# A change to a kernel

A Trainium2 kernel in Tile. Each change is traced through the code before it is run; then its result is given, and at the end why.

## The inputs

From the reference program:

~~~python
D_MODEL = 1024
BATCH = 1
SEQ = 256
DEPTH = 2
GRID_W = 64
CTX_LEN = 256
N_EVEN = (DEPTH + 1) // 2
N_ODD = DEPTH // 2
EPS = 1e-6
ROPE_BASE = 10000.0
CHUNK = 128
Q_BLOCK = 128
RET_HEADS = 8
RET_DK = 64
RET_DV = 64
RET_WIDTH = RET_HEADS * RET_DV
SSD_HEADS = 8
SSD_HEADDIM = 64
SSD_INNER = SSD_HEADS * SSD_HEADDIM
SSD_GROUPS = 2
SSD_STATE = 128
SSD_CONV = 5
CONV_CH = SSD_INNER + 2 * SSD_GROUPS * SSD_STATE
IN0_SPLITS = [RET_WIDTH, 2 * RET_WIDTH, 3 * RET_WIDTH, 4 * RET_WIDTH, 4 * RET_WIDTH + SSD_INNER, 4 * RET_WIDTH + SSD_INNER + CONV_CH]
IN0_WIDTH = 4 * RET_WIDTH + SSD_INNER + CONV_CH + 2 * SSD_HEADS
MIX0_WIDTH = RET_WIDTH + SSD_INNER
MLA_HEADS = 16
QK_NOPE = 64
QK_ROPE = 32
V_HEAD = 64
KV_RANK = 256
Q_RANK = 768
IN1_WIDTH = Q_RANK + KV_RANK + QK_ROPE
MLA_WIDTH = MLA_HEADS * V_HEAD
_FF_CEIL = -(-8 * D_MODEL // 3)
D_FF = -(-_FF_CEIL // 256) * 256
kernel_name = 'hybrid_retention_ssd_mla_prefix_dit'
~~~

The reference program's inputs, by name, type and shape:

~~~text
x: float32 [1, 256, 1024]
c: float32 [1, 1024]
ctx: float32 [1, 256, 1024]
c_ctx: float32 [1024]
w_ada: float32 [2, 1024, 6144]
b_ada: float32 [2, 6144]
w_ffn_gate: float32 [2, 1024, 2816]
w_ffn_up: float32 [2, 1024, 2816]
w_ffn_down: float32 [2, 2816, 1024]
ret_ssd_w_in: float32 [1, 1024, 3600]
ssd_conv_w: float32 [1, 5, 1024]
ssd_conv_b: float32 [1, 1024]
ssd_dt_bias: float32 [1, 2, 8]
ssd_a_log: float32 [1, 2, 8]
ssd_d: float32 [1, 8]
ssd_norm_w: float32 [1, 512]
ret_decay_logit: float32 [1, 2, 8]
ret_gn_w: float32 [1, 512]
ret_ssd_w_out: float32 [1, 1024, 1024]
mla_w_in: float32 [1, 1024, 1056]
mla_q_norm_w: float32 [1, 768]
mla_w_uq: float32 [1, 768, 1536]
mla_kv_norm_w: float32 [1, 256]
mla_w_ukv: float32 [1, 256, 2048]
mla_w_out: float32 [1, 1024, 1024]
final_norm_w: float32 [1024]
~~~

## The kernel

This version passes the check below. Parts that the changes do not touch are left out, as marked.

~~~python
from contextlib import ExitStack
from collections import deque
import numpy as np
import concourse.bass as bass
import concourse.tile as tile
from concourse import mybir
from concourse._compat import with_exitstack
F32 = mybir.dt.float32
F32R = mybir.dt.float32r
I32 = mybir.dt.int32
AF = mybir.ActivationFunctionType
ALU = mybir.AluOpType
AX = mybir.AxisListType
PSUM = bass.MemoryType.PSUM
EPS = 1e-6
NHEAP = 75
LA = 4
LD = 2
PVD = 1
F1 = 3
AS = 1
F2 = 6
MS = {mybir.EngineType.PE}
NRAW = 4
CTX = (0, 256)
LAT = (256, 512)
PC, PBA, PCW, PCB, PGN, PSN, PD, PDT, PAL, PDL, PQN, PKN, PFN = 0, 16, 112, 152, 160, 164, 168, 172, 188, 204, 220, 226, 228
PID, PS2, PS8 = 236, 364, 366
NPRM = 374
CPM, CPR, CEB, CLO = 0, 128, 256, 258
NCST = 386
MAGIC = 0x5F3759DF
class Feed:
    def __init__(self, nc, rawp, tile):
        self.nc, self.rawp, self.tile = nc, rawp, tile
        self.loads, self.units = [], []
        self.raw, self.parts = {}, {}
        self.nl = self.ns = self.nu = 0
        self.last = {}
    def add(self, ap, parts):
        li, c = len(self.loads), 0
        self.loads.append((ap, sum(parts)))
        for n in parts:
            self.last[li] = len(self.units)
            self.units.append((li, c, n))
            c += n
    def load_to(self, li):
        while self.nl <= min(li, len(self.loads) - 1):
            ap, n = self.loads[self.nl]
            t = self.rawp.tile([128, 2112], F32, tag="raw", name="raw")
            self.nc.sync.dma_start(out=t[:, 0:n], in_=ap)
            self.raw[self.nl] = t
            self.nl += 1
    def split_to(self, u, eng=None):
        while self.ns <= min(u, len(self.units) - 1):
# ... lines 56 to 58 left out
            hi, lo = self.tile("wh", F32R), self.tile("wl", F32R)
# ... lines 60 to 66 left out
    def get(self, la):
        u = self.nu
        self.nu += 1
        self.split_to(u + la)
        return self.parts.pop(u)
@with_exitstack
def hybrid_kernel(ctx, tc, xin, prm_in, cst_in, ph_in, wad0, wadr, wad, wv, win0, win, wo0, wgu, wdn, wi1, wukv, wuq, wo1, out, dbg=None):
    nc = tc.nc
    PE, DVE, ACT, POOL = nc.tensor, nc.vector, nc.scalar, nc.gpsimd
    dbg = dbg or {}
    CSE, GSE = DVE, DVE
    cpool = ctx.enter_context(tc.tile_pool(name="cpool", bufs=1))
    small = ctx.enter_context(tc.tile_pool(name="small", bufs=24))
    rawp = ctx.enter_context(tc.tile_pool(name="rawp", bufs=NRAW))
    heap = ctx.enter_context(tc.tile_pool(name="heap", bufs=NHEAP))
    dram = ctx.enter_context(tc.tile_pool(name="dram", bufs=1, space=bass.MemoryType.DRAM))
    psp = ctx.enter_context(tc.tile_pool(name="psp", bufs=8, space=PSUM))
    def T(nm, dt=F32):
        return heap.tile([128, 528], dt, tag="t", name=nm)[:, 0:512]
    def B(nm):
        return psp.tile([128, 512], F32, tag="b", name=nm)
    def S(nm, n=96, dt=F32):
        return small.tile([128, 96], dt, tag="s", name=nm)[:, 0:n]
    def dump(name, src, rows=128):
        if name in dbg:
            nc.sync.dma_start(out=dbg[name], in_=src)
    prm = cpool.tile([128, NPRM], F32, tag="prm", name="prm")
    cst = cpool.tile([128, NCST], F32, tag="cst", name="cst")
    ones = cpool.tile([128, 128], F32, tag="ones", name="ones")
    ident = prm[:, PID:PID + 128]
    feed = Feed(nc, rawp, lambda nm, dt: heap.tile([128, 528], dt, tag="t", name=nm))
# ... lines 98 to 106 left out
    def add_ffn(i):
        for half in range(2):
            for m in range(11):
                feed.add(wgu[i, half * 11 + m], K8 * 2)
            for m in range(8):
                feed.add(wdn[i, half * 8 + m], [512, 512, 384])
# ... lines 113 to 122 left out
    add_ffn(1)
    def split(x, nm, cols=(0, 512)):
        c0, c1 = cols
        hi, lo = T(nm + "h", F32R), T(nm + "l", F32R)
        ACT.copy(hi[:, c0:c1], x[:, c0:c1])
        DVE.tensor_tensor(lo[:, c0:c1], x[:, c0:c1], hi[:, c0:c1].bitcast(F32), op=ALU.subtract)
        return hi, lo
    def mm3(ps, wh, wl, xh, xl, first, last):
        PE.matmul(ps, wh, xh, start=first, stop=False)
        PE.matmul(ps, wh, xl, start=False, stop=False)
        PE.matmul(ps, wl, xh, start=False, stop=last)
    def gemm(x, nk, cols=(0, 512)):
        c0, c1 = cols
        ps = B("g")
        for k in range(nk):
            if k % 4 == 0:
                wh, wl = feed.get(LA)
            xh, xl = x[k]
            w = slice((k % 4) * 128, (k % 4 + 1) * 128)
            mm3(ps[:, c0:c1], wh[:, w], wl[:, w], xh[:, c0:c1], xl[:, c0:c1], k == 0, k == nk - 1)
        return ps
    def gemm_group(x, nk, n_t, cols=(0, 512), on_k=None):
        cols = cols if isinstance(cols, list) else [cols] * n_t
        w = [[feed.get(0) for _ in range((nk + 3) // 4)] for _ in range(n_t)]
        pss = [B("g") for _ in range(n_t)]
        for k in range(nk):
            if on_k:
                on_k(k)
            if k == nk - 1:
                feed.split_to(feed.nu - 1 + LA)
            xh, xl = x[k]
            s = slice((k % 4) * 128, (k % 4 + 1) * 128)
            for n, ps in enumerate(pss):
                c0, c1 = cols[n]
                wh, wl = w[n][k // 4]
                mm3(ps[:, c0:c1], wh[:, s], wl[:, s], xh[:, c0:c1], xl[:, c0:c1], k == 0, k == nk - 1)
        return pss
    def rsqrt(x, n):
        i = S("ri", n, I32)
        DVE.tensor_scalar(out=i, in0=x.bitcast(I32), scalar1=1, scalar2=None, op0=ALU.logical_shift_right)
        r = S("rj", n, I32)
        DVE.tensor_scalar(out=r, in0=i, scalar1=-1, scalar2=MAGIC, op0=ALU.mult, op1=ALU.add)
        r = r.bitcast(F32)
        for a, b, c in ((0.5, None, -1.5), (0.375 ** 0.5, -1.25 / 0.375 ** 0.5, 1.875)):
            t, r2 = S("rt", n), S("rr", n)
            DVE.scalar_tensor_tensor(out=t, in0=r, scalar=a if b else -a, in1=r, op0=ALU.mult, op1=ALU.mult)
            DVE.tensor_tensor(t, t, x, op=ALU.mult)
            if b:
                DVE.scalar_tensor_tensor(out=t, in0=t, scalar=b, in1=t, op0=ALU.add, op1=ALU.mult)
            DVE.scalar_tensor_tensor(out=r2, in0=t, scalar=abs(c), in1=r, op0=ALU.add, op1=ALU.mult)
            r = r2
        return r
    def softplus(x, n):
        na, e, d, s, z, t, m = (S("sp%d" % i, n) for i in range(7))
        DVE.scalar_tensor_tensor(out=na, in0=x, scalar=-1.0, in1=x, op0=ALU.mult, op1=ALU.min)
        ACT.activation(e, na, AF.Exp)
        DVE.tensor_scalar(out=d, in0=e, scalar1=2.0, scalar2=None, op0=ALU.add)
        DVE.reciprocal(d, d)
        DVE.tensor_tensor(s, e, d, op=ALU.mult)
        DVE.tensor_tensor(z, s, s, op=ALU.mult)
        DVE.tensor_scalar(out=t, in0=z, scalar1=1.0 / 15, scalar2=None, op0=ALU.mult)
        for c in (13, 11, 9, 7, 5, 3):
            DVE.scalar_tensor_tensor(out=t, in0=t, scalar=1.0 / c, in1=z, op0=ALU.add, op1=ALU.mult)
        DVE.scalar_tensor_tensor(out=t, in0=t, scalar=1.0, in1=s, op0=ALU.add, op1=ALU.mult)
        DVE.tensor_scalar(out=m, in0=x, scalar1=0.0, scalar2=None, op0=ALU.max)
        r = S("spr", n)
        DVE.scalar_tensor_tensor(out=r, in0=t, scalar=2.0, in1=m, op0=ALU.mult, op1=ALU.add)
        return r
    def bcast_rows(r, nch):
        ps = B("rb")
        for c in range(nch):
            PE.matmul(ps[:, c * 128:(c + 1) * 128], r[:, c:c + 1].to_broadcast([128, 128]), ident, start=True, stop=True)
        return ps
    def rstd(sumsqs, chunks, n):
        ps = B("st")
        nch = len(chunks)
        ms = None
        for i, q in enumerate(sumsqs):
            o = i * nch
            for j, c in enumerate(chunks):
                PE.matmul(ps[:, o + j:o + j + 1], q[:, c * 128:(c + 1) * 128], ones[:, 0:1], start=True, stop=True)
            m = S("ms", nch)
            if ms is None:
                DVE.tensor_scalar(out=m, in0=ps[:, o:o + nch], scalar1=1.0 / n, scalar2=EPS, op0=ALU.mult, op1=ALU.add)
            else:
                DVE.scalar_tensor_tensor(out=m, in0=ps[:, o:o + nch], scalar=1.0 / n, in1=ms, op0=ALU.mult, op1=ALU.add)
            ms = m
        return bcast_rows(rsqrt(ms, nch), nch)
    class SumSq:
        def __init__(self, cols):
            self.cols, self.acc = cols, []
        def add(self, x, last=False):
            c0, c1 = self.cols
            q = T("sq")
            ACT.activation(q[:, c0:c1], x[:, c0:c1], AF.Square)
            if last or not self.acc:
                self.acc.append(q)
            else:
                POOL.tensor_tensor(self.acc[0][:, c0:c1], self.acc[0][:, c0:c1], q[:, c0:c1], op=ALU.add)
    mod = [cpool.tile([128, 48, 2], F32, tag="mod%d" % l, name="mod%d" % l) for l in range(2)]
    badj = cpool.tile([128, 2, 48], F32, tag="badj", name="badj")
    csil = cpool.tile([128, 8, 32], F32, tag="csil", name="csil")
    piece_in, piece_ps = {}, {}
    def piece_load(k):
        piece_in[k] = [T("pc") for _ in range(4)]
        for g in range(4):
            nc.sync.dma_start(out=piece_in[k][g], in_=wad0[k, g])
    def piece_mm(k):
        t = piece_in.pop(k)
        ps = piece_ps[k] = B("ad")
        for i in range(2):
            for g in range(4):
                PE.matmul(ps[32 * g:32 * g + 32, 0:256], csil[:, 2 * g + i, :], t[g][:, i * 256:i * 256 + 256], start=(i == 0), stop=(i == 1), tile_position=(0, 32 * g))
    def piece_sel(k):
        ev = T("adev")
        ACT.copy(ev[:, 0:256], piece_ps.pop(k)[:, 0:256])
        p2 = B("ad2")
        for b in range(2):
            PE.matmul(p2[:, 2 * b:2 * b + 2], ev[:, b * 128:(b + 1) * 128], prm[:, PS2:PS2 + 2], start=True, stop=True)
        m = mod[0][:, 0:16, :].rearrange("p (s k) r -> p s k r", s=2)[:, :, k, :]
        bb = badj[:, 0, 0:16].rearrange("p (s k) -> p s k", s=2)[:, :, k:k + 1]
        DVE.tensor_tensor(m, p2[:, 0:4].rearrange("p (s r) -> p s r", s=2), bb.to_broadcast([128, 2, 2]), op=ALU.add)
# ... lines 245 to 247 left out
    def ada_load(n=1):
        for _ in range(n):
# ... lines 250 to 252 left out
            if i < 16 or i >= 32:
                r = rawp.tile([128, 2112], F32, tag="raw", name="ar")
# ... lines 255 to 264 left out
        ps = B("ad")
# ... lines 266 to 288 left out
    def ada_all():
        for i in range(5):
            yield from ada_gen(i)
            ada_done[0] = i + 1
    ada_it = ada_all()
    def ada_step(n=1):
        for _ in range(n):
            next(ada_it, None)
    def ada_until(i):
        while ada_done[0] < i:
            if next(ada_it, "end") == "end":
                break
    def modulate(h, rb, l, shift, scale, parts, x):
        c0, c1 = parts[0][0], parts[-1][1]
        def on_k(k):
            u, a, hi, lo = T("nu"), T("na"), T("xh", F32R), T("xl", F32R)
            DVE.tensor_tensor(u[:, c0:c1], h[k][:, c0:c1], rb[:, 0:c1 - c0], op=ALU.mult)
            for p, q, r in parts:
                sc, sh = mod[l][:, scale * 8 + k, r:r + 1], mod[l][:, shift * 8 + k, r:r + 1]
                ACT.activation(hi[:, p:q], u[:, p:q], AF.Identity, bias=sh, scale=sc)
                DVE.tensor_scalar(out=a[:, p:q], in0=u[:, p:q], scalar1=sc, scalar2=sh, op0=ALU.mult, op1=ALU.add)
            DVE.tensor_tensor(lo[:, c0:c1], a[:, c0:c1], hi[:, c0:c1].bitcast(F32), op=ALU.subtract)
            x.append((hi, lo))
        return on_k
    BOTH = [(0, 256, 1), (256, 512, 0)]
    LATP = [(256, 512, 0)]
# ... lines 315 to 325 left out
    cc = prm[:, PC:PC + 16]
    th = S("th", 16)
    ACT.activation(th, cc, AF.Tanh, scale=0.5)
    DVE.tensor_scalar(out=th, in0=th, scalar1=0.5, scalar2=0.5, op0=ALU.mult, op1=ALU.add)
# ... lines 330 to 332 left out
        DVE.tensor_scalar(out=badj[:, :, o:o + 8], in0=badj[:, :, o:o + 8], scalar1=1.0, scalar2=None, op0=ALU.add)
    with tc.manual_schedule(engines=MS):
        sps = [B("st") for _ in range(4)]
        acc = [None, None]
        NS = 2
# ... lines 338 to 353 left out
        ms = S("ms", 4)
# ... lines 355 to 360 left out
        rb = bcast_rows(r, 4)
        piece_sel(0)
        rs = T("rs")
        ACT.copy(rs, rb)
        DVE.tensor_tensor(h[0], h[0], rb, op=ALU.mult)
        rb = None
        for k in range(1, 8):
            POOL.tensor_tensor(h[k], h[k], rs, op=ALU.mult)
    x0 = []
    def on_k(k):
        a, hi, lo = T("na"), T("xh", F32R), T("xl", F32R)
        for p, q, r in BOTH:
            sc, sh = mod[0][:, 8 + k, r:r + 1], mod[0][:, k, r:r + 1]
            ACT.activation(hi[:, p:q], h[k][:, p:q], AF.Identity, bias=sh, scale=sc)
            DVE.tensor_scalar(out=a[:, p:q], in0=h[k][:, p:q], scalar1=sc, scalar2=sh, op0=ALU.mult, op1=ALU.add)
        DVE.tensor_tensor(lo, a, hi.bitcast(F32), op=ALU.subtract)
        x0.append((hi, lo))
    gps = [B("g") for _ in range(6)]
    def group_mm(k):
        xh, xl = x0[k]
        w = [feed.get(2) for _ in range(2)]
        for n, ps in enumerate(gps):
            wh, wl = w[n // 3]
            sl = slice((n % 3) * 128, (n % 3 + 1) * 128)
            mm3(ps, wh[:, sl], wl[:, sl], xh, xl, k == 0, k == 7)
# ... lines 386 to 409 left out
    la_r = cpool.tile([128, 16], F32, tag="lar", name="la_r")
    nd = S("nd", 16)
    DVE.tensor_scalar(out=nd, in0=prm[:, PDL:PDL + 16], scalar1=-1.0, scalar2=None, op0=ALU.mult)
    spd = softplus(nd, 16)
    DVE.tensor_scalar(out=la_r, in0=spd, scalar1=-1.0, scalar2=None, op0=ALU.mult)
    na = cpool.tile([128, 16], F32, tag="na", name="na")
    ACT.activation(na, prm[:, PAL:PAL + 16], AF.Exp)
    DVE.tensor_scalar(out=na, in0=na, scalar1=-1.0, scalar2=None, op0=ALU.mult)
    def silu(u, eng):
        t = T("th")
        ACT.activation(t, u, AF.Tanh)
        if eng is DVE:
            DVE.scalar_tensor_tensor(out=u, in0=t, scalar=1.0, in1=u, op0=ALU.add, op1=ALU.mult)
        else:
            ACT.activation(t, t, AF.Copy, bias=1.0)
            eng.tensor_tensor(u, u, t, op=ALU.mult)
    chalf = cpool.tile([128, 48], F32, tag="chalf", name="chalf")
    DVE.tensor_scalar(out=chalf, in0=prm[:, PCW:PCW + 48], scalar1=0.5, scalar2=None, op0=ALU.mult)
    def conv(m, src, eng=None):
        eng = eng or DVE
        acc = T("cv")
        w = lambda d: chalf[:, 5 * m + d:5 * m + d + 1]
        ACT.activation(acc, src, AF.Identity, bias=chalf[:, 40 + m:41 + m], scale=w(2))
        a3 = acc.rearrange("p (s t) -> p s t", s=2)
        p3 = src.rearrange("p (s t) -> p s t", s=2)
        for d in (0, 1, 3, 4):
            o = d - 2
            lo, hi = max(0, -o), 256 - max(0, o)
            eng.scalar_tensor_tensor(out=a3[:, :, lo:hi], in0=p3[:, :, lo + o:hi + o], scalar=w(d), in1=a3[:, :, lo:hi], op0=ALU.mult, op1=ALU.add)
        return acc
    vc = [T("vc") for _ in range(4)]
    dtr = S("dtr", 64).rearrange("p (c n) -> p c n", c=4)
    wvp = [feed.get(0) for _ in range(8)]
    xbc = []
    for c in range(4):
# ... lines 445 to 457 left out
        for hf in range(2):
# ... lines 459 to 463 left out
            DVE.tensor_tensor(vc[c][:, hf * 256:(hf + 1) * 256].rearrange("p (n d) -> p n d", n=4), v3,
                              sm.unsqueeze(2).to_broadcast([128, 4, 64]), op=ALU.add)
            DVE.tensor_tensor(dtr[:, c, hf * 8:hf * 8 + 8], ps[:, 256:264], prm[:, PDT + hf * 8:PDT + hf * 8 + 8], op=ALU.add)
    wvp = vps = ps = None
    for c in range(4):
        dump("vc%d" % c, vc[c])
    dump("x0h", x0[0][0].bitcast(F32))
    tri = T("tri")
    nc.sync.dma_start(out=tri, in_=ph_in[0])
    rop = T("rop")
    nc.sync.dma_start(out=rop, in_=ph_in[1])
    efc, ebc = T("ef"), T("eb")
    nc.sync.dma_start(out=efc, in_=ph_in[2])
    nc.sync.dma_start(out=ebc, in_=ph_in[3])
    spt = softplus(dtr.rearrange("p c n -> p (c n)"), 64)
    dt = cpool.tile([128, 4, 16], F32, tag="dt", name="dt")
    DVE.tensor_copy(dt, spt.rearrange("p (c n) -> p c n", c=4))
    la = cpool.tile([128, 4, 16], F32, tag="la", name="la")
    DVE.tensor_tensor(la, dt, na.unsqueeze(1).to_broadcast([128, 4, 16]), op=ALU.mult)
    ddt = cpool.tile([128, 4, 8], F32, tag="ddt", name="ddt")
    DVE.tensor_tensor(ddt, dt[:, :, 0:8], dt[:, :, 8:16], op=ALU.subtract)
    cum = cpool.tile([128, 4, 16], F32, tag="cum", name="cum")
    tot = cpool.tile([128, 4, 16], F32, tag="tot", name="tot")
    wj = cpool.tile([128, 4, 16], F32, tag="wj", name="wj")
    etot = cpool.tile([128, 4, 16], F32, tag="etot", name="etot")
    cumd = dram.tile([24, 512], F32, tag="cumd", name="cumd")
    wfar = cpool.tile([128, 16], F32, tag="wfar", name="wfar")
# ... lines 491 to 508 left out
        DVE.tensor_scalar(out=cx[0:8, 128:256], in0=cumr[0:8, 384:512], scalar1=cumr[0:8, 383:384], scalar2=None, op0=ALU.add)
        DVE.tensor_scalar(out=cx[32:40, 256:384], in0=cumr[32:40, 256:384], scalar1=cumr[32:40, 384:385], scalar2=None, op0=ALU.add)
# ... lines 511 to 514 left out
        DVE.tensor_tensor(wj, tot, cum, op=ALU.subtract)
        ACT.activation(wj, wj, AF.Exp)
        DVE.tensor_tensor(wj, wj, dt, op=ALU.mult)
# ... lines 518 to 538 left out
    xst = []
    def xs_transpose():
        for c in range(4):
            ps = B("tp")
            for m in range(4):
                PE.transpose(ps[:, m * 128:(m + 1) * 128], xbc[m][:, c * 128:(c + 1) * 128], ident)
            t = T("xst")
            ACT.copy(t, ps)
            xst.append(t)
            yield
    yssd = []
    xm = [None] * 8
    raw = {}
    ysp = [None]
    def ssd_scores(g):
        bm, cm = xbc[4 + g], xbc[6 + g]
        res = []
        for parts in (((0, 0, 512),), ((1, 0, 512),), ((2, 256, 512), (3, 256, 512))):
            ps = B("sc")
            o = 0
            for j, i0, i1 in parts:
                PE.matmul(ps[:, o:o + i1 - i0], bm[:, j * 128:(j + 1) * 128], cm[:, i0:i1], start=True, stop=True)
                o += i1 - i0
            t = T("sc")
            ACT.copy(t, ps)
            res.append(t)
        xbc[4 + g] = xbc[6 + g] = None
        return res
    bcs = {}
    def bc_load(hd):
        for d in range(3):
            bcs[hd, d] = T("bc")
            nc.sync.dma_start(out=bcs[hd, d], in_=cumd[8 * d + hd:8 * d + hd + 1, :].to_broadcast([128, 512]))
    def ssd_mask(hd, sc):
        if hd < 7:
            bc_load(hd + 1)
        u = [bcs.pop((hd, d)) for d in range(3)]
        M, sel = T("M"), T("sel")
        v4 = lambda t: t.rearrange("p (c i) -> p c i", c=4)
        v22 = lambda t: t.rearrange("p (a b i) -> p a b i", a=2, b=2)
        POOL.tensor_tensor(v4(M), v4(u[0]), cum[:, :, hd:hd + 1].to_broadcast([128, 4, 128]), op=ALU.subtract)
        for c in range(4):
            cc = slice(c * 128, (c + 1) * 128)
            DVE.scalar_tensor_tensor(out=M[:, cc], in0=u[1][:, cc], scalar=cum[:, c, 8 + hd:9 + hd], in1=M[:, cc], op0=ALU.subtract, op1=ALU.min)
            POOL.tensor_scalar(out=sel[:, cc], in0=cst[:, CLO:CLO + 128], scalar1=ddt[:, c, hd:hd + 1], scalar2=dt[:, c, 8 + hd:9 + hd], op0=ALU.mult, op1=ALU.add)
        ACT.activation(M, M, AF.Exp)
        DVE.tensor_tensor(M, M, sel, op=ALU.mult)
        two = sel
        ACT.activation(u[2], u[2], AF.Exp)
        ACT.activation(v22(u[0])[:, :, 1, :], v22(u[0])[:, :, 1, :], AF.Exp)
        ACT.activation(v22(u[1])[:, :, 0, :], v22(u[1])[:, :, 0, :], AF.Exp)
        far = ((wfar[:, hd:hd + 1], wj[:, 0, 8 + hd:9 + hd]), (wj[:, 1, hd:hd + 1], wfar[:, 8 + hd:9 + hd]))
        blk = lambda t, c: t[:, c * 128:(c + 1) * 128]
        am = [T("am") for _ in range(3)]
        a = [am[0], am[1], am[2][:, 0:256], am[2][:, 256:512]]
        for j in range(2):
            i = 1 - j
            DVE.tensor_tensor(blk(a[j], j), blk(sc[j], j), blk(M, j), op=ALU.mult)
            DVE.scalar_tensor_tensor(out=blk(a[j], i), in0=blk(sc[j], i), scalar=wj[:, j, 8 * j + hd:8 * j + hd + 1], in1=blk(u[j], i), op0=ALU.mult, op1=ALU.mult)
            tw = two[:, 256 * j:256 * j + 256]
            POOL.tensor_scalar(out=tw, in0=u[2][:, 0:256], scalar1=far[j][0], scalar2=None, op0=ALU.mult)
            DVE.scalar_tensor_tensor(out=tw, in0=u[2][:, 256:512], scalar=far[j][1], in1=tw, op0=ALU.mult, op1=ALU.add)
            DVE.tensor_tensor(a[j][:, 256:512], sc[j][:, 256:512], tw, op=ALU.mult)
        for j in (2, 3):
            i = 5 - j
            o, oi, d = (j - 2) * 128, (i - 2) * 128, j - 2
            s2 = sc[2][:, d * 256:(d + 1) * 256]
            DVE.tensor_tensor(a[j][:, o:o + 128], s2[:, o:o + 128], blk(M, j), op=ALU.mult)
            DVE.scalar_tensor_tensor(out=a[j][:, oi:oi + 128], in0=s2[:, oi:oi + 128], scalar=wj[:, j, 8 * d + hd:8 * d + hd + 1], in1=blk(u[d], i), op0=ALU.mult, op1=ALU.mult)
        return a
    def pv(ps, hds, v, a):
        for j in range(4):
            i0 = 0 if j < 2 else 256
            for n, hd in enumerate(hds):
                PE.matmul(ps[64 * n:64 * n + 64, i0:512], v[j][:, hd * 64:hd * 64 + 64], a[n][j],
                          start=(j == 0), stop=(j == 3), tile_position=(0, 64 * n))
    def ssd_gen():
        bc_load(0)
        sc = ssd_scores(0)
        yield
        yield from xs_transpose()
        a = {}
        def heads(p):
            ps = B("ys")
            pv(ps, (2 * p, 2 * p + 1), xst, (a.pop(2 * p), a.pop(2 * p + 1)))
            y = xbc[p]
            DVE.scalar_tensor_tensor(out=y, in0=xbc[p], scalar=prm[:, PD + p:PD + p + 1], in1=ps, op0=ALU.mult, op1=ALU.add)
            yssd.append(y)
        for hd in range(8):
            if hd == 4:
                sc = ssd_scores(1)
            a[hd] = ssd_mask(hd, sc)
            yield
            if hd % 2 == PVD % 2 and hd >= PVD:
                heads(len(yssd))
                yield
        for p in range(len(yssd), 4):
            heads(p)
            yield
    def rope(ps, scale):
        t = T("qk")
        ACT.activation(t, ps, AF.Copy, scale=scale)
        return t
    def rope2(t):
        tl = t[:, 256:512]
        ps = B("pm")
        PE.matmul(ps[:, 0:256], cst[:, CPR:CPR + 128], tl, start=True, stop=True)
        r = T("rt")
        DVE.tensor_tensor(r[:, 0:256], ps[:, 0:256], rop[:, 256:512], op=ALU.mult)
        POOL.tensor_tensor(tl, tl, rop[:, 0:256], op=ALU.mult)
        DVE.tensor_tensor(tl, tl, r[:, 0:256], op=ALU.add)
    H2 = (slice(0, 64), slice(64, 128))
    def lay(p):
        t = raw.pop(("k", p))
        ks = [T("ks", F32R) for _ in range(2)]
        for n in range(2):
            a, b = H2[n], H2[1 - n]
            ACT.copy(ks[n][a, :], t[a, :])
            DVE.tensor_tensor(ks[n][b, :], t[a, :], ks[n][a, :].bitcast(F32), op=ALU.subtract)
        t = raw.pop(("q", p))
        qd = [T("qd", F32R) for _ in range(2)]
        ql = T("ql", F32R)
        for n in range(2):
            a, b = H2[n], H2[1 - n]
            ACT.copy(qd[n][a, :], t[a, :])
            POOL.tensor_copy(qd[n][b, :], t[a, :])
            DVE.tensor_tensor(ql[a, :], t[a, :], qd[n][a, :].bitcast(F32), op=ALU.subtract)
        return ks, qd, ql
    yret = {}
    def ret_masks(hd):
        f, b = T("mf"), T("mb")
        ACT.activation(f, efc, AF.Exp, scale=la_r[:, hd:hd + 1])
        ACT.activation(b, ebc, AF.Exp, scale=la_r[:, 8 + hd:9 + hd])
        POOL.affine_select(out=f[:, 0:128], in_=f[:, 0:128], compare_op=ALU.is_ge, fill=0.0, base=0, pattern=[[1, 128]], channel_multiplier=-1)
        POOL.affine_select(out=b[:, 128:256], in_=b[:, 128:256], compare_op=ALU.is_gt, fill=0.0, base=0, pattern=[[-1, 128]], channel_multiplier=1)
        f2 = f.rearrange("p (a b i) -> p a b i", a=2, b=2)
        b2 = b.rearrange("p (a b i) -> p a b i", a=2, b=2)
        POOL.tensor_tensor(f2[:, :, 0, :], f2[:, :, 0, :], b2[:, :, 1, :], op=ALU.add)
        POOL.tensor_tensor(f[:, 384:512], f[:, 384:512], b[:, 0:128], op=ALU.add)
        POOL.tensor_tensor(b[:, 256:384], b[:, 256:384], f[:, 128:256], op=ALU.add)
        POOL.tensor_copy(b2[:, :, 1, :], f2[:, :, 0, :])
        return f, b
    def ret_gen():
        for p in range(4):
            mk = [ret_masks(2 * p), ret_masks(2 * p + 1)]
            yield
            while ("k", p) not in raw:
                yield
            ks, qd, ql = lay(p)
            yield
            yps = B("yr")
            def scores(j):
                i0 = 0 if j < 2 else 256
                w = 512 - i0
                am = []
                for n in range(2):
                    ps = B("rs")
                    s = slice(j * 128, (j + 1) * 128)
                    PE.matmul(ps[:, 0:w], ks[n][:, s], qd[n][:, i0:512], start=True, stop=False)
                    PE.matmul(ps[:, 0:w], ks[n][H2[n], s], ql[H2[n], i0:512], start=False, stop=True)
                    f, b = mk[n]
                    a = T("ra")
                    DVE.tensor_tensor(a[:, 0:w], ps[:, 0:w], (f, b, f, b)[j][:, 0:w], op=ALU.mult)
                    am.append(a)
                return am
            am = scores(0)
            for j in range(4):
                i0 = 0 if j < 2 else 256
                w = 512 - i0
                nx = scores(j + 1) if j < 3 else None
                for n in range(2):
                    hd = 2 * p + n
                    PE.matmul(yps[H2[n], i0:512], vc[j][:, hd * 64:hd * 64 + 64], am[n][:, 0:w], start=(j == 0), stop=(j == 3), tile_position=(0, 64 * n))
                am = nx
                yield
            y, q = T("yr"), T("yq")
            ACT.copy(y, yps)
            ACT.activation(q, yps, AF.Square)
            ks = qd = ql = mk = yps = None
            yield
            ps = B("gn")
            for c in range(4):
                PE.matmul(ps[:, 2 * c:2 * c + 2], q[:, c * 128:(c + 1) * 128], cst[:, CEB:CEB + 2], start=True, stop=True)
            ms = S("ms", 8)
            DVE.tensor_scalar(out=ms, in0=ps[:, 0:8], scalar1=1.0 / 64, scalar2=EPS, op0=ALU.mult, op1=ALU.add)
            r = rsqrt(ms, 8)
            re = T("re")
            DVE.tensor_copy(re.rearrange("p (n d) -> p n d", n=8), r.unsqueeze(2).to_broadcast([128, 8, 64]))
            q = ps = None
            yield
            rb = B("rb")
            for c in range(4):
                PE.matmul(rb[:, c * 128:(c + 1) * 128], re[:, c * 128:(c + 1) * 128], ident, start=True, stop=True)
            DVE.scalar_tensor_tensor(out=y, in0=y, scalar=prm[:, PGN + p:PGN + p + 1], in1=rb, op0=ALU.mult, op1=ALU.mult)
            re = rb = None
            yret[p] = y
            yield
    side = deque([ssd_gen(), ret_gen()])
    def fill(n):
        while n > 0 and side:
            try:
                next(side[0])
                n -= 1
            except StopIteration:
                side.popleft()
    def gate():
        ps = gemm(x0, 8)
        t = T("zg")
        ACT.activation(t, ps, AF.Copy, scale=0.5)
        silu(t, GSE)
        return t
    for p in range(4):
        for key, scale in (("q", 1.0), ("k", 0.125)):
            t = rope(gemm(x0, 8), scale)
            fill(F1)
            rope2(t)
            raw[key, p] = t
            ada_step(AS)
    rop = t = None
    sss = SumSq((0, 512))
    zg = {}
    def gated():
        for p in list(zg):
            if p in yret:
                y = yret.pop(p)
                DVE.tensor_tensor(y, y, zg.pop(p), op=ALU.mult)
                xm[4 + p] = split(y, "m")
    for m in range(8):
        t = gate()
        if m < 4:
            while len(yssd) <= m:
                fill(1)
            y = yssd[m]
            DVE.tensor_tensor(y, y, t, op=ALU.mult)
            sss.add(y, last=(m == 3))
        else:
            zg[m - 4] = t
        if m == 3:
            rs = rstd(sss.acc, [0, 1, 2, 3], 512)
            for p in range(4):
                DVE.scalar_tensor_tensor(out=yssd[p], in0=yssd[p], scalar=prm[:, PSN + p:PSN + p + 1], in1=rs, op0=ALU.mult, op1=ALU.mult)
                xm[p] = split(yssd[p], "m")
            rs = yssd = sss = None
        t = None
        fill(F2)
        gated()
        ada_step(2 - AS)
    fill(1000)
    gated()
    x0 = vc = xst = xbc = zg = yret = None
    efc = ebc = None
    ada_until(1)
    h = []
    for k in range(8):
        t = T("h")
        nc.sync.dma_start(out=t, in_=xin[k])
        h.append(t)
    def residual(k, ps, l, gate, parts):
        for a, b, r in parts:
            DVE.scalar_tensor_tensor(out=h[k][:, a:b], in0=ps[:, a:b], scalar=mod[l][:, gate * 8 + k, r:r + 1], in1=h[k][:, a:b], op0=ALU.mult, op1=ALU.add)
    def project(x, l, gate, parts, tick=lambda: None):
        cols = (parts[0][0], parts[-1][1])
        ss = SumSq(cols)
        k = 0
        pss = gemm_group(x, 8, 4, cols)
        for k in range(8):
            ps = pss[k] if k < 4 else gemm(x, 8, cols)
            residual(k, ps, l, gate, parts)
            ss.add(h[k], last=(k == 7))
            tick()
        return ss
    def ffn(l, ss, parts, started=lambda: None, tick=lambda: None):
        cols = (parts[0][0], parts[-1][1])
        c0, c1 = cols
        chunks = list(range(c0 // 128, c1 // 128))
        rb = rstd(ss.acc, chunks, 1024)
        x = []
        on_k = modulate(h, rb, l, 3, 4, parts, x)
        so = SumSq(cols)
        for half in range(2):
            hid = []
            pre = None
            for m in range(11):
                if half == 0 and m < 2:
                    if m == 0:
                        pre = gemm_group(x, 8, 4, cols, on_k=on_k)
                    pg, pu = pre[2 * m], pre[2 * m + 1]
                else:
                    pre = None
                    pg = gemm(x, 8, cols)
                    pu = gemm(x, 8, cols)
                sg = T("sg")
                ACT.activation(sg[:, c0:c1], pg[:, c0:c1], AF.Silu)
                DVE.tensor_tensor(sg[:, c0:c1], sg[:, c0:c1], pu[:, c0:c1], op=ALU.mult)
                hid.append(split(sg, "hd", cols))
                if half == 0 and m == 1:
                    started()
            if half == 1:
                x = None
            for k in range(8):
                ps = gemm(hid, 11, cols)
                residual(k, ps, l, 5, parts)
                if half == 1:
                    so.add(h[k], last=(k == 7))
                if half == 1:
                    tick()
            hid = None
        return so
    ss = project(xm, 0, 2, BOTH, tick=ada_load)
    xm = None
    dump("h1", h[1])
    ada_until(2)
    ss = ffn(0, ss, BOTH, started=lambda: ada_until(3), tick=ada_load)
    dump("h2", h[1])
    rb = rstd(ss.acc, [0, 1, 2, 3], 1024)
    x1 = []
    on_k = modulate(h, rb, 1, 0, 1, BOTH, x1)
# ... lines 856 to 858 left out
    pss = gemm_group(x1, 8, 7, cols=[(0, 512)] * 3 + [LAT] * 4, on_k=on_k)
# ... lines 860 to 869 left out
    def rope_mla(t, o):
        ps = B("pm")
        tl = t[:, o:o + 256]
        PE.matmul(ps[:, 0:256], cst[:, CPM:CPM + 128], tl, start=True, stop=True)
        r = T("rr")
        DVE.tensor_tensor(r[:, 0:256], ps[:, 0:256], mS, op=ALU.mult)
        DVE.tensor_tensor(tl, tl, mC, op=ALU.mult)
        DVE.tensor_tensor(tl, tl, r[:, 0:256], op=ALU.add)
# ... lines 878 to 882 left out
        ps = pss[3 + m] if m < 4 else gemm(x1, 8, LAT)
        t = T("cq")
        ACT.copy(t[:, 256:512], ps[:, 256:512])
        ssq.add(ps, last=(m == 5))
# ... lines 887 to 895 left out
    SC = float(96.0 ** -0.5)
# ... lines 897 to 900 left out
    def dmar(o, i):
        nc.sync.dma_start(out=o.bitcast(F32), in_=i.bitcast(F32))
    def place_k(p, ps):
        for n in range(2):
            kH[2 * p + n], kL[2 * p + n] = T("kH", F32R), T("kL", F32R)
            hi, lo, s = kH[2 * p + n], kL[2 * p + n], ps[H2[n], :]
            ACT.copy(hi[0:64, :], s)
            DVE.tensor_tensor(lo[0:64, :], s, hi[0:64, :].bitcast(F32), op=ALU.subtract)
            dmar(hi[64:96, :], kpeh[0:32, :])
            dmar(lo[64:96, :], kpel[0:32, :])
    def place_v(c, u, ps):
        v = T("va")
        ACT.copy(v, ps)
        va[c, u] = v
    def place_q(p, ps):
        qH[p], qL[p] = T("qH", F32R), T("qL", F32R)
        for n in range(2):
            o = slice(256 * n, 256 * n + 256)
            s = ps[H2[n], 256:512]
            ACT.copy(qH[p][0:64, o], s)
            DVE.tensor_tensor(qL[p][0:64, o], s, qH[p][0:64, o].bitcast(F32), op=ALU.subtract)
            g = (2 * p + n) % 4
            dmar(qH[p][64:96, o], qpe[p // 2][0][32 * g:32 * g + 32, 0:256])
            dmar(qL[p][64:96, o], qpe[p // 2][1][32 * g:32 * g + 32, 0:256])
# ... lines 925 to 961 left out
    def scores(hd):
        p, o = hd // 2, (hd % 2) * 256
        P = []
# ... lines 965 to 977 left out
    def turn(P, pt):
        for qt in range(2):
            ps = B("tp")
            for c in range(4):
                PE.transpose(ps[:, c * 128:(c + 1) * 128], P[qt][:, c * 128:(c + 1) * 128], ident)
            o = pt.rearrange("p (c q) -> p c q", c=4)[:, :, qt * 128:(qt + 1) * 128]
            (ACT.copy if qt == 0 else DVE.tensor_copy)(o, ps.rearrange("p (c q) -> p c q", c=4))
    def attend(p, pt):
        ps = B("ya")
        for c in range(4):
            for n in range(2):
                hd = 2 * p + n
                PE.matmul(ps[H2[n], 0:256], va[c, hd // 8][:, (hd % 8) * 64:(hd % 8) * 64 + 64], pt[:, n * 1024 + c * 256:n * 1024 + c * 256 + 256],
                          start=(c == 0), stop=(c == 3), tile_position=(0, 64 * n))
        hi, lo = T("oh", F32R), T("ol", F32R)
        ACT.copy(hi[:, 256:512], ps[:, 0:256])
        DVE.tensor_tensor(lo[:, 256:512], ps[:, 0:256], hi[:, 256:512].bitcast(F32), op=ALU.subtract)
        xo.append((hi, lo))
    def attention():
        Ps, pts = {}, {}
        for hd in range(18):
# ... lines 999 to 1005 left out
            if hd >= 2:
                p = (hd - 2) // 2
                if hd % 2 == 0:
                    pts[p] = rawp.tile([128, 2112], F32, tag="raw", name="pt")
# ... lines 1010 to 1015 left out
    for _ in half_steps(0):
# ... lines 1017 to 1022 left out
    for _ in half_steps(1):
# ... lines 1024 to 1027 left out
    for _ in att:
# ... lines 1029 to 1031 left out
    ss = project(xo, 1, 2, LATP)
    xo = None
    dump("h3", h[1][:, 256:512])
    ss = ffn(1, ss, LATP)
    dump("h4", h[1][:, 256:512])
    rb = rstd(ss.acc, [2, 3], 1024)
    for k in range(8):
        o = T("o")
        DVE.scalar_tensor_tensor(out=o[:, 0:256], in0=h[k][:, 256:512], scalar=prm[:, PFN + k:PFN + k + 1], in1=rb[:, 0:256], op0=ALU.mult, op1=ALU.mult)
        (nc.sync if k % 2 == 0 else nc.scalar).dma_start(out=out[k], in_=o[:, 0:256])
def _consts():
    f = np.float32
    p = np.arange(128)
    cst = np.zeros((128, NCST), f)
# ... lines 1046 to 1066 left out
    def tables(rot):
        t = np.arange(256)
        row, col = (t // 64).astype(f), (t % 64).astype(f)
        n = rot // 4
        inv = np.power(f(10000.0), -np.arange(n, dtype=f) / f(n)).astype(f)
        ang = np.concatenate([row[:, None] * inv, col[:, None] * inv], -1).astype(f)
        return np.cos(ang).T, np.sin(ang).T
    c, s = tables(64)
    ph[1, :, 0:256] = np.tile(c, (4, 1))
    ph[1, :, 256:512] = np.tile(np.concatenate([-s, s]), (2, 1))
    c, s = tables(32)
    ph[4, :, 0:256] = np.tile(np.concatenate([c, c]), (4, 1))
    ph[4, :, 256:512] = np.tile(np.concatenate([-s, s]), (4, 1))
    return pc, cst, ph
def _layout(inp):
# ... lines 1082 to 1085 left out
    cols = lambda v: v.reshape(-1, 128).T
    rows = lambda v: np.broadcast_to(v.reshape(1, -1), (128, v.size))
    cc = np.stack([cols(g["c"][0]), cols(g["c_ctx"])], -1).reshape(128, 16)
# ... lines 1089 to 1099 left out
    a["wad"] = np.stack([wa[1][:, s * 2048:(s + 1) * 2048].reshape(8, 128, 4, 512).transpose(0, 2, 1, 3) for s in range(2)])
    def tiles(w, nk, n_per):
        m = w.shape[1] // 128
        t = w.reshape(nk, 128, m, 128).transpose(2, 1, 0, 3).reshape(m, 128, nk * 128)
        return t.reshape(m // n_per, n_per, 128, nk * 128).transpose(0, 2, 1, 3).reshape(m // n_per, 128, n_per * nk * 128)
# ... lines 1105 to 1121 left out
    t = tiles(np.concatenate([w[:, 768:1024], np.tile(w[:, 1024:1056], (1, 4)), w[:, 0:768], w[:, 0:128]], 1), 8, 2)
# ... lines 1123 to 1131 left out
_ORDER = ["xin", "prm", "cst", "ph", "wad0", "wadr", "wad", "wv", "win0", "win", "wo0", "wgu", "wdn", "wi1", "wukv", "wuq", "wo1"]
def kernel(**inputs):
# ... lines 1134 to 1138 left out
    for name in _ORDER:
        a = np.ascontiguousarray(laid[name])
        arrays[f"in_{name}_dram"] = a
        args.append(nc.dram_tensor(f"in_{name}_dram", a.shape, mybir.dt.from_np(a.dtype), kind="ExternalInput").ap())
    out = nc.dram_tensor("out_0_dram", (8, 128, 256), F32, kind="ExternalOutput").ap()
# ... lines 1144 to 1149 left out
~~~

## The check

Each version is built for the chip and then run in the instruction-level simulator with its race detector on. The run must end, and the outputs must be finite and agree with the reference within bounds. A version can fail by a data race, a semaphore race, a deadlock, NaN or inf, wrong values, a read of memory that it has not written, or a refusal by the build. The simulator fills memory that was never written with NaN and refuses most reads of bytes that still belong to an earlier tile. Tile gives a tile its slot at its first write; tiles of one tag take their slots in the order in which the code first writes them, while other ready work may be reordered; a deadlock over slots is found when the kernel is built.

## Change 1, to the kernel above

~~~diff
--- before.py
+++ after.py
@@ -16,10 +16,13 @@
 NHEAP = 75
 LA = 4
 LD = 2
-PVD = 1
+PVD = 2
 F1 = 3
-AS = 1
-F2 = 6
+FA, RK = (1, 3, 5, 7), 3
+RS = 3
+ADA, ADB, FB = (2,), (2,), (1, 3, 4, 5, 7)
+NGP = 5
+F2 = 4
 MS = {mybir.EngineType.PE}
 NRAW = 4
 CTX = (0, 256)
@@ -74,7 +77,7 @@
     nc = tc.nc
     PE, DVE, ACT, POOL = nc.tensor, nc.vector, nc.scalar, nc.gpsimd
     dbg = dbg or {}
-    CSE, GSE = DVE, DVE
+    CSE, GSE, MSE, AFE = DVE, DVE, POOL, DVE
     cpool = ctx.enter_context(tc.tile_pool(name="cpool", bufs=1))
     small = ctx.enter_context(tc.tile_pool(name="small", bufs=24))
     rawp = ctx.enter_context(tc.tile_pool(name="rawp", bufs=NRAW))
@@ -131,7 +134,7 @@
         PE.matmul(ps, wh, xh, start=first, stop=False)
         PE.matmul(ps, wh, xl, start=False, stop=False)
         PE.matmul(ps, wl, xh, start=False, stop=last)
-    def gemm(x, nk, cols=(0, 512)):
+    def gemm(x, nk, cols=(0, 512), mid=None):
         c0, c1 = cols
         ps = B("g")
         for k in range(nk):
@@ -140,6 +143,8 @@
             xh, xl = x[k]
             w = slice((k % 4) * 128, (k % 4 + 1) * 128)
             mm3(ps[:, c0:c1], wh[:, w], wl[:, w], xh[:, c0:c1], xl[:, c0:c1], k == 0, k == nk - 1)
+            if mid:
+                mid(k)
         return ps
     def gemm_group(x, nk, n_t, cols=(0, 512), on_k=None):
         cols = cols if isinstance(cols, list) else [cols] * n_t
@@ -193,7 +198,7 @@
         for c in range(nch):
             PE.matmul(ps[:, c * 128:(c + 1) * 128], r[:, c:c + 1].to_broadcast([128, 128]), ident, start=True, stop=True)
         return ps
-    def rstd(sumsqs, chunks, n):
+    def rstd_r(sumsqs, chunks, n):
         ps = B("st")
         nch = len(chunks)
         ms = None
@@ -207,7 +212,9 @@
             else:
                 DVE.scalar_tensor_tensor(out=m, in0=ps[:, o:o + nch], scalar=1.0 / n, in1=ms, op0=ALU.mult, op1=ALU.add)
             ms = m
-        return bcast_rows(rsqrt(ms, nch), nch)
+        return rsqrt(ms, nch)
+    def rstd(sumsqs, chunks, n):
+        return bcast_rows(rstd_r(sumsqs, chunks, n), len(chunks))
     class SumSq:
         def __init__(self, cols):
             self.cols, self.acc = cols, []
@@ -470,11 +477,6 @@
     dump("x0h", x0[0][0].bitcast(F32))
     tri = T("tri")
     nc.sync.dma_start(out=tri, in_=ph_in[0])
-    rop = T("rop")
-    nc.sync.dma_start(out=rop, in_=ph_in[1])
-    efc, ebc = T("ef"), T("eb")
-    nc.sync.dma_start(out=efc, in_=ph_in[2])
-    nc.sync.dma_start(out=ebc, in_=ph_in[3])
     spt = softplus(dtr.rearrange("p c n -> p (c n)"), 64)
     dt = cpool.tile([128, 4, 16], F32, tag="dt", name="dt")
     DVE.tensor_copy(dt, spt.rearrange("p (c n) -> p c n", c=4))
@@ -548,7 +550,7 @@
             yield
     yssd = []
     xm = [None] * 8
-    raw = {}
+    zg, yret = {}, {}
     ysp = [None]
     def ssd_scores(g):
         bm, cm = xbc[4 + g], xbc[6 + g]
@@ -569,7 +571,7 @@
         for d in range(3):
             bcs[hd, d] = T("bc")
             nc.sync.dma_start(out=bcs[hd, d], in_=cumd[8 * d + hd:8 * d + hd + 1, :].to_broadcast([128, 512]))
-    def ssd_mask(hd, sc):
+    def ssd_exps(hd):
         if hd < 7:
             bc_load(hd + 1)
         u = [bcs.pop((hd, d)) for d in range(3)]
@@ -580,38 +582,40 @@
         for c in range(4):
             cc = slice(c * 128, (c + 1) * 128)
             DVE.scalar_tensor_tensor(out=M[:, cc], in0=u[1][:, cc], scalar=cum[:, c, 8 + hd:9 + hd], in1=M[:, cc], op0=ALU.subtract, op1=ALU.min)
-            POOL.tensor_scalar(out=sel[:, cc], in0=cst[:, CLO:CLO + 128], scalar1=ddt[:, c, hd:hd + 1], scalar2=dt[:, c, 8 + hd:9 + hd], op0=ALU.mult, op1=ALU.add)
+            ACT.activation(sel[:, cc], cst[:, CLO:CLO + 128], AF.Identity, bias=dt[:, c, 8 + hd:9 + hd], scale=ddt[:, c, hd:hd + 1])
         ACT.activation(M, M, AF.Exp)
-        DVE.tensor_tensor(M, M, sel, op=ALU.mult)
-        two = sel
         ACT.activation(u[2], u[2], AF.Exp)
         ACT.activation(v22(u[0])[:, :, 1, :], v22(u[0])[:, :, 1, :], AF.Exp)
         ACT.activation(v22(u[1])[:, :, 0, :], v22(u[1])[:, :, 0, :], AF.Exp)
+        return u, M, sel
+    def ssd_mask(hd, sc, u, M, sel):
+        MSE.tensor_tensor(M, M, sel, op=ALU.mult)
+        two = sel
         far = ((wfar[:, hd:hd + 1], wj[:, 0, 8 + hd:9 + hd]), (wj[:, 1, hd:hd + 1], wfar[:, 8 + hd:9 + hd]))
         blk = lambda t, c: t[:, c * 128:(c + 1) * 128]
-        am = [T("am") for _ in range(3)]
-        a = [am[0], am[1], am[2][:, 0:256], am[2][:, 256:512]]
+        a0 = T("a0")
+        w = lambda d, j: wj[:, j, 8 * d + hd:8 * d + hd + 1]
+        DVE.tensor_tensor(blk(a0, 0), blk(sc[0], 0), blk(M, 0), op=ALU.mult)
+        DVE.tensor_tensor(blk(M, 1), blk(sc[1], 1), blk(M, 1), op=ALU.mult)
+        m2 = M.rearrange("p (c i) -> p c i", c=4)[:, 2:4]
+        DVE.tensor_tensor(m2, sc[2].rearrange("p (c i) -> p c i", c=4)[:, 0:4:3], m2, op=ALU.mult)
+        DVE.scalar_tensor_tensor(out=blk(a0, 1), in0=blk(sc[0], 1), scalar=w(0, 0), in1=blk(u[0], 1), op0=ALU.mult, op1=ALU.mult)
+        DVE.scalar_tensor_tensor(out=blk(u[1], 0), in0=blk(sc[1], 0), scalar=w(1, 1), in1=blk(u[1], 0), op0=ALU.mult, op1=ALU.mult)
+        DVE.scalar_tensor_tensor(out=blk(u[0], 3), in0=blk(sc[2], 1), scalar=w(0, 2), in1=blk(u[0], 3), op0=ALU.mult, op1=ALU.mult)
+        DVE.scalar_tensor_tensor(out=blk(u[1], 2), in0=blk(sc[2], 2), scalar=w(1, 3), in1=blk(u[1], 2), op0=ALU.mult, op1=ALU.mult)
         for j in range(2):
-            i = 1 - j
-            DVE.tensor_tensor(blk(a[j], j), blk(sc[j], j), blk(M, j), op=ALU.mult)
-            DVE.scalar_tensor_tensor(out=blk(a[j], i), in0=blk(sc[j], i), scalar=wj[:, j, 8 * j + hd:8 * j + hd + 1], in1=blk(u[j], i), op0=ALU.mult, op1=ALU.mult)
             tw = two[:, 256 * j:256 * j + 256]
-            POOL.tensor_scalar(out=tw, in0=u[2][:, 0:256], scalar1=far[j][0], scalar2=None, op0=ALU.mult)
+            ACT.activation(tw, u[2][:, 0:256], AF.Copy, scale=far[j][0])
             DVE.scalar_tensor_tensor(out=tw, in0=u[2][:, 256:512], scalar=far[j][1], in1=tw, op0=ALU.mult, op1=ALU.add)
-            DVE.tensor_tensor(a[j][:, 256:512], sc[j][:, 256:512], tw, op=ALU.mult)
-        for j in (2, 3):
-            i = 5 - j
-            o, oi, d = (j - 2) * 128, (i - 2) * 128, j - 2
-            s2 = sc[2][:, d * 256:(d + 1) * 256]
-            DVE.tensor_tensor(a[j][:, o:o + 128], s2[:, o:o + 128], blk(M, j), op=ALU.mult)
-            DVE.scalar_tensor_tensor(out=a[j][:, oi:oi + 128], in0=s2[:, oi:oi + 128], scalar=wj[:, j, 8 * d + hd:8 * d + hd + 1], in1=blk(u[d], i), op0=ALU.mult, op1=ALU.mult)
-        return a
+            AFE.tensor_tensor(tw if j else a0[:, 256:512], sc[j][:, 256:512], tw, op=ALU.mult)
+        return ((0, 0, a0), (1, 128, blk(M, 1)), (1, 0, blk(u[1], 0)), (1, 256, two[:, 256:512]),
+                (2, 256, blk(M, 2)), (2, 384, blk(u[0], 3)), (3, 384, blk(M, 3)), (3, 256, blk(u[1], 2)))
     def pv(ps, hds, v, a):
-        for j in range(4):
-            i0 = 0 if j < 2 else 256
+        for q in range(8):
             for n, hd in enumerate(hds):
-                PE.matmul(ps[64 * n:64 * n + 64, i0:512], v[j][:, hd * 64:hd * 64 + 64], a[n][j],
-                          start=(j == 0), stop=(j == 3), tile_position=(0, 64 * n))
+                j, i0, m = a[n][q]
+                PE.matmul(ps[64 * n:64 * n + 64, i0:i0 + m.shape[1]], v[j][:, hd * 64:hd * 64 + 64], m,
+                          start=(q == 0), stop=(q == 7), tile_position=(0, 64 * n))
     def ssd_gen():
         bc_load(0)
         sc = ssd_scores(0)
@@ -624,10 +628,16 @@
             y = xbc[p]
             DVE.scalar_tensor_tensor(out=y, in0=xbc[p], scalar=prm[:, PD + p:PD + p + 1], in1=ps, op0=ALU.mult, op1=ALU.add)
             yssd.append(y)
+        nx = ssd_exps(0)
+        yield
         for hd in range(8):
             if hd == 4:
                 sc = ssd_scores(1)
-            a[hd] = ssd_mask(hd, sc)
+            ex = nx
+            if hd < 7:
+                nx = ssd_exps(hd + 1)
+                yield
+            a[hd] = ssd_mask(hd, sc, *ex)
             yield
             if hd % 2 == PVD % 2 and hd >= PVD:
                 heads(len(yssd))
@@ -635,6 +645,8 @@
         for p in range(len(yssd), 4):
             heads(p)
             yield
+        xst.clear()
+    raw = {}
     def rope(ps, scale):
         t = T("qk")
         ACT.activation(t, ps, AF.Copy, scale=scale)
@@ -661,10 +673,9 @@
         for n in range(2):
             a, b = H2[n], H2[1 - n]
             ACT.copy(qd[n][a, :], t[a, :])
-            POOL.tensor_copy(qd[n][b, :], t[a, :])
+            ACT.copy(qd[n][b, :], t[a, :])
             DVE.tensor_tensor(ql[a, :], t[a, :], qd[n][a, :].bitcast(F32), op=ALU.subtract)
         return ks, qd, ql
-    yret = {}
     def ret_masks(hd):
         f, b = T("mf"), T("mb")
         ACT.activation(f, efc, AF.Exp, scale=la_r[:, hd:hd + 1])
@@ -678,8 +689,8 @@
         POOL.tensor_tensor(b[:, 256:384], b[:, 256:384], f[:, 128:256], op=ALU.add)
         POOL.tensor_copy(b2[:, :, 1, :], f2[:, :, 0, :])
         return f, b
-    def ret_gen():
-        for p in range(4):
+    def ret_gen(p0, p1):
+        for p in range(p0, p1):
             mk = [ret_masks(2 * p), ret_masks(2 * p + 1)]
             yield
             while ("k", p) not in raw:
@@ -714,7 +725,7 @@
             y, q = T("yr"), T("yq")
             ACT.copy(y, yps)
             ACT.activation(q, yps, AF.Square)
-            ks = qd = ql = mk = yps = None
+            ks = qd = ql = mk = yps = am = nx = f = b = None
             yield
             ps = B("gn")
             for c in range(4):
@@ -730,10 +741,9 @@
             for c in range(4):
                 PE.matmul(rb[:, c * 128:(c + 1) * 128], re[:, c * 128:(c + 1) * 128], ident, start=True, stop=True)
             DVE.scalar_tensor_tensor(out=y, in0=y, scalar=prm[:, PGN + p:PGN + p + 1], in1=rb, op0=ALU.mult, op1=ALU.mult)
-            re = rb = None
             yret[p] = y
+            y = re = rb = None
             yield
-    side = deque([ssd_gen(), ret_gen()])
     def fill(n):
         while n > 0 and side:
             try:
@@ -741,22 +751,56 @@
                 n -= 1
             except StopIteration:
                 side.popleft()
+    todo, zs = [], []
+    def roped():
+        key, p, t = todo.pop()
+        rope2(t)
+        raw[key, p] = t
+    def midA(k):
+        if k in FA:
+            fill(1)
+        if k == RK and todo:
+            roped()
+        if k in ADA:
+            ada_step()
+    def midB(k):
+        if k in FB:
+            fill(1)
+        if k == RK and todo:
+            roped()
+        if k in ADB:
+            ada_step()
+    sss = SumSq((0, 512))
+    def ssd_fin():
+        while len(zs) < 4:
+            yield
+        for m in range(4):
+            DVE.tensor_tensor(yssd[m], yssd[m], zs[m], op=ALU.mult)
+            sss.add(yssd[m], last=(m == 3))
+            if m % 2:
+                yield
+        r = rstd_r(sss.acc, [0, 1, 2, 3], 512)
+        yield
+        rs = bcast_rows(r, 4)
+        for p in range(4):
+            DVE.scalar_tensor_tensor(out=yssd[p], in0=yssd[p], scalar=prm[:, PSN + p:PSN + p + 1], in1=rs, op0=ALU.mult, op1=ALU.mult)
+            xm[p] = split(yssd[p], "m")
+        yield
     def gate():
-        ps = gemm(x0, 8)
+        ps = gemm(x0, 8, mid=midB)
         t = T("zg")
         ACT.activation(t, ps, AF.Copy, scale=0.5)
         silu(t, GSE)
         return t
+    side = deque([ssd_gen(), ret_gen(0, RS), ssd_fin(), ret_gen(RS, 4)])
+    rop, efc, ebc = T("rop"), T("ef"), T("eb")
+    nc.sync.dma_start(out=rop, in_=ph_in[1])
     for p in range(4):
         for key, scale in (("q", 1.0), ("k", 0.125)):
-            t = rope(gemm(x0, 8), scale)
-            fill(F1)
-            rope2(t)
-            raw[key, p] = t
-            ada_step(AS)
-    rop = t = None
-    sss = SumSq((0, 512))
-    zg = {}
+            t = rope(gemm(x0, 8, mid=midA), scale)
+            todo.append((key, p, t))
+    nc.sync.dma_start(out=efc, in_=ph_in[2])
+    nc.sync.dma_start(out=ebc, in_=ph_in[3])
     def gated():
         for p in list(zg):
             if p in yret:
@@ -766,43 +810,27 @@
     for m in range(8):
         t = gate()
         if m < 4:
-            while len(yssd) <= m:
-                fill(1)
-            y = yssd[m]
-            DVE.tensor_tensor(y, y, t, op=ALU.mult)
-            sss.add(y, last=(m == 3))
+            zs.append(t)
         else:
             zg[m - 4] = t
-        if m == 3:
-            rs = rstd(sss.acc, [0, 1, 2, 3], 512)
-            for p in range(4):
-                DVE.scalar_tensor_tensor(out=yssd[p], in0=yssd[p], scalar=prm[:, PSN + p:PSN + p + 1], in1=rs, op0=ALU.mult, op1=ALU.mult)
-                xm[p] = split(yssd[p], "m")
-            rs = yssd = sss = None
-        t = None
-        fill(F2)
         gated()
-        ada_step(2 - AS)
-    fill(1000)
-    gated()
-    x0 = vc = xst = xbc = zg = yret = None
-    efc = ebc = None
-    ada_until(1)
+    x0 = t = None
     h = []
     for k in range(8):
         t = T("h")
         nc.sync.dma_start(out=t, in_=xin[k])
         h.append(t)
+    t = None
     def residual(k, ps, l, gate, parts):
         for a, b, r in parts:
             DVE.scalar_tensor_tensor(out=h[k][:, a:b], in0=ps[:, a:b], scalar=mod[l][:, gate * 8 + k, r:r + 1], in1=h[k][:, a:b], op0=ALU.mult, op1=ALU.add)
-    def project(x, l, gate, parts, tick=lambda: None):
+    def project(x, l, gate, parts, tick=lambda: None, NG=4, on_k=None):
         cols = (parts[0][0], parts[-1][1])
         ss = SumSq(cols)
         k = 0
-        pss = gemm_group(x, 8, 4, cols)
+        pss = gemm_group(x, 8, NG, cols, on_k=on_k)
         for k in range(8):
-            ps = pss[k] if k < 4 else gemm(x, 8, cols)
+            ps = pss[k] if k < NG else gemm(x, 8, cols)
             residual(k, ps, l, gate, parts)
             ss.add(h[k], last=(k == 7))
             tick()
@@ -844,8 +872,14 @@
                     tick()
             hid = None
         return so
-    ss = project(xm, 0, 2, BOTH, tick=ada_load)
-    xm = None
+    def tail(k):
+        if k == 3:
+            fill(1000)
+            gated()
+            ada_until(1)
+    ss = project(xm, 0, 2, BOTH, tick=ada_load, NG=NGP, on_k=tail)
+    xm = vc = xst = xbc = zg = yssd = None
+    efc = ebc = rop = None
     dump("h1", h[1])
     ada_until(2)
     ss = ffn(0, ss, BOTH, started=lambda: ada_until(3), tick=ada_load)
~~~

### Trace

1. The hunks in order.
- Constants: `PVD` 1→2, `F2` 4. New `FA`, `RK`, `RS`, `ADA`, `ADB`, `FB`, `NGP`; `AS` goes.
- `MSE` is POOL, `AFE` is DVE.
- `gemm` gains `mid(k)`; `rstd` splits into `rstd_r` and the broadcast.
- `rop`, `efc`, `ebc` and their three loads (heap tag `t`) leave the place after `tri`.
- `ssd_mask` splits into `ssd_exps` and `ssd_mask`; products go in place into `M`, `u[0]`, `u[1]`, `sel`, plus one new tile `a0`. Some POOL work moves to ACT.
- `pv` becomes eight matmuls per head in the `ys` PSUM bank.
- `ssd_gen` runs its exponentials one head ahead and clears `xst` at the end.
- `lay` replaces a POOL copy by an ACT copy; `ret_gen(p0, p1)` takes a range and drops more names.
- `todo`, `roped`, `midA`, `midB`, `ssd_fin` are new; `side` has four generators. The loads of `rop`, `efc`, `ebc` reappear around the q/k loop.
- The gate loop shrinks; `project` gets `NG` and `on_k`; `tail` drains the generators at k == 3.

2. `pv` coverage. Is every score block placed once? q=0 is `(0, 0, a0)`, 512 wide, start=True, so it writes columns 0:512 for j=0. For j=1: `blk(M, 1)` at 128, `blk(u[1], 0)` at 0, `two[:, 256:512]` at 256. For j=2: `M` block 2 at 256, `u[0]` block 3 at 384. For j=3: `M` block 3 at 384, `u[1]` block 2 at 256. The old ranges were 0:512 for j<2 and 256:512 otherwise, so the sets agree. The two heads write partitions 0:64 and 64:128. The Trainium skill's PSUM page puts the zero region at one bank by the written quadrants, so the second head's start leaves the first head's bits alone.

3. Block arithmetic. Old j=2: o=0, oi=128, d=0, giving sc[2] block 0 with `M` block 2, and sc[2] block 1 with `wj[:, 2, hd]` and `u[0]` block 3. Old j=3: sc[2] block 3 with `M` block 3, and block 2 with `wj[:, 3, 8+hd]` and `u[1]` block 2. New: `[:, 0:4:3]` selects blocks 0 and 3 against `M` blocks 2:4; `w(0, 2)` and `w(1, 3)` are the same columns. `ssd_exps` exponentiates `u[0]` blocks 1 and 3 and `u[1]` blocks 0 and 2, exactly those consumed. Values agree.

4. In-place hazards. Does `two` get overwritten while still needed as `sel`? `MSE.tensor_tensor(M, M, sel, op=ALU.mult)` comes first in program order, and the later writes of `tw` are tracked as write-after-read. For j=0 the result lands in `a0[:, 256:512]`, for j=1 in `tw` itself, as `tw if j else a0[:, 256:512]` states. `a0` blocks 0 and 1 come from the two preceding DVE lines, so all 512 columns are written.

5. Operand legality. `MSE` on POOL reads `M` and `sel`, both in SBUF. `AF.Identity` takes [128,1] bias and scale from `dt` and `ddt`; `AF.Copy` takes a [128,1] scale from `wfar` or `wj`. The skill's ScalarE page allows pointer scale and bias operands. No PSUM operand reaches POOL.

6. Yields of `ssd_gen`, counted to see when the next generator begins. After `ssd_scores(0)`: 1. `xs_transpose`: 2 to 5. After `ssd_exps(0)`: 6. hd=0: 7, 8. hd=1: 9, 10. hd=2: 11, 12, and `heads(0)` at 13, since 2 % 2 == PVD % 2. hd=3: 14, 15. hd=4: 16, 17, 18. hd=5: 19, 20. hd=6: 21, 22, 23. hd=7: 24 only, as `if hd < 7` is false. The last loop runs `heads(3)`: 25. Pops of `a` are (0,1), (2,3), (4,5), (6,7), all present.

7. Fills during the q/k loop. `midA` calls `fill(1)` for k in (1, 3, 5, 7): 4 per gemm. The loop has 4 × 2 = 8 gemms, hence 32 fills. Fills 1–4 are in gemm 1, 21–24 in gemm 6, 25–28 in gemm 7, 29–32 in gemm 8. Fill 25 is the last ssd yield, at k=1 of gemm 7 (q of p=3). Fill 26, at k=3, meets StopIteration after `xst.clear()`; `side.popleft()` runs with n still 1, and `next(side[0])` enters `ret_gen(0, 3)`.

8. What does fill 26 read? `mk = [ret_masks(2 * p), ret_masks(2 * p + 1)]` comes before the first yield. `ret_masks(0)` issues `ACT.activation(f, efc, AF.Exp, ...)` and `ACT.activation(b, ebc, AF.Exp, ...)`. Who has written `efc` by then? `rop, efc, ebc = T("rop"), T("ef"), T("eb")` only names the tiles; the next line loads `rop` alone. `nc.sync.dma_start(out=efc, in_=ph_in[2])` and the `ebc` line sit after both `for` loops, so they are issued after gemm 8. The old loads were removed with the hunk after `tri`.

9. Could something postpone the generator until the loads? The only wait inside `ret_gen` is `while ("k", p) not in raw`, placed after `ret_masks`, and ("k", 0) is roped at k=3 of gemm 3 anyway. `fill` tests nothing but `side`. Left-out lines lie before or after this stretch, except `ada_gen`, reached by `ada_step`; nothing printed suggests that it touches `efc`, whose name is bound only immediately before the loop. Tile orders conflicting accesses in trace order, so the later DMA is a write after these reads and supplies no data to them. Fills 26 to 32 give seven ret steps: masks, lay, four score steps and the y copy of p=0. Those masks, and the products built on them, rest on unwritten bytes. Only p=1 onward, from `midB`, follows the loads.

10. Remaining places. `midB` gives 5 × 8 = 40 fills, 72 in all. Needed: 25, then 3 × 9 = 27 (52), `ssd_fin` 4 (56), and `ret_gen(3, 4)` 9 (65). So `xm[0:4]` is set before `project`, and ("k", 3) is roped in the first gate. `rop` is loaded before the first `roped`.

11. Slots. Near hd=4 the formable live count is about 73 of 75: x0 16, vc 4, xbc 4, xst 4, rop 1, sc 3, head tiles 24, split weights 12, raw q/k 5. Whether `ada_gen` adds heap tiles is in left-out lines, so the total cannot be closed and a slot deadlock remains possible, not shown.

12. Weighing. The score arithmetic and PSUM grouping hold. The read of `efc` and `ebc` at fill 26, ahead of their only writes, follows from printed lines on every schedule. The expected first failure is a read of memory never written; a heap deadlock at build is the lesser alternative, and NaN in the output is another face of the same fault.

Verdict before the run: it reads memory that it has not written, or goes out of bounds (chance of passing: 4 in 100).

### Result

The version read memory that it had not written, or went out of bounds.

~~~text
RuntimeError: Attempt to read data for sbuf tensor ef_1232 (id: 246) accessed memory that's potentially conflicting with
  - xst_1299 (line 88, id: 260)
~~~

## Trying a fix

Steps 8 and 9 found this fault: ef_1232 is the `efc` tile that `ret_masks` reads before its load, and xst_1299 is an `xst` tile on the conflicting bytes. The loads must precede the first masks; placing them in `ret_gen`, after `xst.clear()`, spares heap slots during the SSD heads.

~~~diff
--- before.py
+++ after.py
@@ -692,4 +692,7 @@
     def ret_gen(p0, p1):
         for p in range(p0, p1):
+            if p == 0:
+                nc.sync.dma_start(out=efc, in_=ph_in[2])
+                nc.sync.dma_start(out=ebc, in_=ph_in[3])
             mk = [ret_masks(2 * p), ret_masks(2 * p + 1)]
             yield
@@ -800,6 +803,4 @@
             t = rope(gemm(x0, 8, mid=midA), scale)
             todo.append((key, p, t))
-    nc.sync.dma_start(out=efc, in_=ph_in[2])
-    nc.sync.dma_start(out=ebc, in_=ph_in[3])
     def gated():
         for p in list(zg):
~~~

Both tiles are written once, before the first `ret_masks`, and remain for all four pairs. Their two slots are taken after the SSD head tiles have mostly gone, so the count of 73 near hd=4 does not grow. The main risk is a later slot deadlock: left-out attention lines may need more slots than are free. The printed counts before `project` leave room, so a pass is more likely than not. Chance of passing: 66 in 100.

The patched version passed the check.

The build and run confirm that both tables now reach `ret_masks` in time, and that the forecast's slot deadlock did not occur; the patched version was not run on a chip. The patch cures the fault and keeps the change. The loads are issued directly ahead of the first masks. No single hunk was tested alone.

## Why change 1 failed

Tile orders conflicting accesses as the code traces them: a write traced after a read supplies that read with nothing, and the check refuses most reads of bytes that still belong to another tile. Naming a tile gives it neither slot nor data. How `ef` came by its address is not printed.

In the first kernel the same read was protected by loads issued after `tri`, before any generator ran.

A chip would be harmed too: by the code, the masks of p=0 are built from foreign bytes, and the later DMA cannot supply them.

The trace in hindsight. Steps 6 to 9 decided it. Recounted, their 25 yields and 32 fills hold, as do the 72 fills, the 65 needed, and the sum of 73 in step 11. Step 11 left a slot deadlock open because of left-out lines; the failing version was built and ran up to the bad read, and the patched version has no such deadlock either. Step 9 rested partly on the unprinted `ada_gen`, and the message bears it out. It was wrong to name `ada_gen` as the only exception among the left-out lines: `gemm` also reaches the left-out lines of `split_to` through `feed.get`. The conclusion about `efc` stands. The failing run does not test the score arithmetic of steps 2 and 3; the patched version keeps those lines and gives right values.

To carry over. When a load is moved past a loop that advances side generators, count the generator's yields against the loop's fills, including the step that passes StopIteration on to the next generator, and check that the load is still traced before the first reader.
